# A change to a kernel

A Trainium2 kernel in Tile. Each change is traced through the code before it is run; then its result is given, and at the end why.

## The inputs

From the reference program:

~~~python
D_MODEL = 1024
BATCH = 1
SEQ = 512
DEPTH = 1
DEC_BATCH = 8
DEC_SEQ = 1
PAST_LEN = 4096
PAGE_SIZE = 128
D_CONV_A = D_MODEL
K_A = 3
EXPAND = 2
D_INNER = EXPAND * D_MODEL
HEAD_DIM = 64
N_HEADS = D_INNER // HEAD_DIM
N_GROUPS = 4
HEADS_PER_GROUP = N_HEADS // N_GROUPS
D_STATE = 128
K_B = 4
CHUNK = 128
D_XBC = D_INNER + 2 * N_GROUPS * D_STATE
D_FF = 4 * D_MODEL
EPS = 1e-6
_SECTION_WIDTHS = [D_CONV_A, D_CONV_A, D_CONV_A, D_INNER, D_XBC, N_HEADS, D_MODEL, D_MODEL]
SPLIT_POINTS = [int(v) for v in np.cumsum(_SECTION_WIDTHS)[:-1]]
D_IN_PROJ = int(sum(_SECTION_WIDTHS))
kernel_name = 'hybrid_shortconv_ssd_decoder_step'
_drawn_inputs = setup_inputs
def setup_inputs(seed: int = 0) -> dict:
    key = jax.random.key(seed)
    ks = jax.random.split(key, 32)
    f32 = jnp.float32
    def nrm(k, shape, scale):
        return jax.random.normal(k, shape, f32) * scale
    Ld = DEPTH
    dt0 = jnp.exp(jax.random.uniform(ks[10], (Ld, N_HEADS), f32, math.log(1e-3), math.log(1e-1)))
    return {
        'x_prompt': nrm(ks[0], (BATCH, SEQ, D_MODEL), 1.0),
        'x_sample': nrm(ks[1], (DEC_BATCH, DEC_SEQ, D_MODEL), 1.0),
        'c_prompt': nrm(ks[2], (BATCH, D_MODEL), 1.0),
        'c_sample': nrm(ks[3], (DEC_BATCH, D_MODEL), 1.0),
        'state_shortconv': nrm(ks[4], (Ld, DEC_BATCH, K_A - 1, D_CONV_A), 1.0),
        'state_ssm_conv': nrm(ks[5], (Ld, DEC_BATCH, K_B - 1, D_XBC), 1.0),
        'state_ssm': nrm(ks[6], (Ld, DEC_BATCH, N_HEADS, HEAD_DIM, D_STATE), 0.5),
        'w_ada': nrm(ks[7], (Ld, D_MODEL, 6 * D_MODEL), 0.5 * D_MODEL ** -0.5),
        'b_ada': nrm(ks[8], (Ld, 6 * D_MODEL), 0.02),
        'norm1_g': 1.0 + nrm(ks[9], (Ld, D_MODEL), 0.05),
        'w_in': nrm(ks[11], (Ld, D_MODEL, D_IN_PROJ), D_MODEL ** -0.5),
        'conv_a_w': nrm(ks[12], (Ld, K_A, D_CONV_A), K_A ** -0.5),
        'w_a_out': nrm(ks[13], (Ld, D_CONV_A, D_MODEL), D_CONV_A ** -0.5),
        'conv_b_w': nrm(ks[14], (Ld, K_B, D_XBC), K_B ** -0.5),
        'conv_b_b': nrm(ks[15], (Ld, D_XBC), 0.02),
        'dt_bias': dt0 + jnp.log(-jnp.expm1(-dt0)),
        'a_log': jnp.log(jax.random.uniform(ks[16], (Ld, N_HEADS), f32, 1.0, 16.0)),
        'd_skip': 1.0 + nrm(ks[17], (Ld, N_HEADS), 0.1),
        'ssm_norm_g': 1.0 + nrm(ks[18], (Ld, D_INNER), 0.05),
        'w_b_out': nrm(ks[19], (Ld, D_INNER, D_MODEL), D_INNER ** -0.5),
        'w_o': nrm(ks[20], (Ld, D_MODEL, D_MODEL), D_MODEL ** -0.5),
        'norm2_g': 1.0 + nrm(ks[21], (Ld, D_MODEL), 0.05),
        'w_mlp1': nrm(ks[22], (Ld, D_MODEL, D_FF), D_MODEL ** -0.5),
        'w_mlp2': nrm(ks[23], (Ld, D_FF, D_MODEL), D_FF ** -0.5),
        'norm_f_g': 1.0 + nrm(ks[24], (D_MODEL,), 0.05),
    }
def setup_inputs(seed=0):
    import zlib
    import numpy as np
    out = dict(_drawn_inputs(seed))
    spreads = {}
    factors = {'d_skip': 7.04, 'ssm_norm_g': 6.596, 'norm2_g': 3.544}
    for name, (base, spread) in spreads.items():
        noise = np.random.default_rng([zlib.crc32(name.encode()), seed]).standard_normal(out[name].shape)
        drawn = base * np.exp(spread * noise) if base else spread * noise
        out[name] = __import__('jax').numpy.asarray(drawn.astype(out[name].dtype))
    for name, factor in factors.items():
        out[name] = (out[name] * factor).astype(out[name].dtype)
    return out
~~~

## The kernel

This version passes the check below. Parts that the changes do not touch are left out, as marked.

~~~python
from contextlib import ExitStack
import concourse.bass as bass
import concourse.tile as tile
from concourse import mybir
from concourse._compat import with_exitstack
from concourse.masks import make_identity, make_upper_triangular
F32 = mybir.dt.float32
F32R = mybir.dt.float32r
BF16 = mybir.dt.bfloat16
AF = mybir.ActivationFunctionType
ALU = mybir.AluOpType
AX = mybir.AxisListType
PSUM = bass.MemoryType.PSUM
DRAM = bass.MemoryType.DRAM
P = 128
D = 1024
KT = D // P
NP = 512
NS = 8
T = NP + NS
TH = T // 2
PART = ((256, 520), (0, 256))
PART_C = ((2, 3, 4), (0, 1))
NC = NP // P
NPAIR = 16
NXB = 24
NFF = 32
SLOT = 530
NSLOT = 63
EPS = 1e-6
PLAN = {'silu': [5, 10],
 'decay': [12, 15],
 'decay_from': 2,
 'decay_load': 7,
 'mask': [14, 15],
 'tok': [12, 15],
 'state': [15, 21],
 'out': [19, 25],
 'bc_silu': [7, 7],
 'bc': [12, 12],
 'split': [3, 3],
 'evac': 0,
 'order': {'scan3': 2, 'scan2': 5, 'scan1': 5, 'scan_w': -2, 'scan_m': 5},
 'split2': [0, 1],
 'evac2': 1,
 'ada': [14, 41],
 'ada_load': 10,
 'prep': 6,
 'slice': 12,
 'slice_load': 8,
 'rows': 5,
 'rows_a': 56,
 'ya': 6,
 'square': 6,
 'scale': [25, 38, 46, 55],
 'rstd': 11,
 'rstd_s': 17,
 'dt': [1, 10, 13],
 'u3': 9,
 'make_u2': 6,
 'lo_u2': 4,
 'hm': [1, 3],
 'last': [0, 2]}
C_B, C_C, C_H, C_Z, C_X = 0, 1024, 2048, 3072, 5120
C_DT, C_GA, C_GB = 8192, 8224, 9248
@with_exitstack
def tile_hybrid_step(
    ctx: ExitStack,
    tc: tile.TileContext,
    x_prompt, x_sample, c_prompt, c_sample, state_shortconv, state_ssm_conv, state_ssm,
    w_ada, b_ada, norm1_g, w_in, conv_a_w, w_a_out, conv_b_w, conv_b_b, dt_bias, a_log,
    d_skip, ssm_norm_g, w_b_out, w_o, norm2_g, w_mlp1, w_mlp2, norm_f_g,
    y_prompt, y_sample, nsc_prompt, nbc_prompt, nss_prompt, nsc_sample, nbc_sample, nss_sample,
):
# ... lines 75 to 78 left out
    V, S, G, PE, SY = nc.vector, nc.scalar, nc.gpsimd, nc.tensor, nc.sync
    cp = ctx.enter_context(tc.tile_pool(name="cp", bufs=1))
    wp = ctx.enter_context(tc.tile_pool(name="wp", bufs=3))
    ap = ctx.enter_context(tc.tile_pool(name="ap", bufs=NSLOT))
    sp = ctx.enter_context(tc.tile_pool(name="sp", bufs=4))
    pp = ctx.enter_context(tc.tile_pool(name="pp", bufs=2, space=PSUM))
    dp = ctx.enter_context(tc.tile_pool(name="dp", bufs=1, space=DRAM))
# ... lines 86 to 88 left out
    uid = [0]
    def nm(s):
        uid[0] += 1
        return f"{s}_{uid[0]}"
    def const(shape, name, dtype=F32):
        return cp.tile(shape, dtype, name=name, tag=name)
    def act(name, dtype=F32):
        return ap.tile([P, SLOT], dtype, name=nm(name), tag="act", bufs=NSLOT)
    def pre(name):
        return ap.tile([P, SLOT], F32, name=nm(name), tag="pre", bufs=3)
    def small(shape, name):
        return sp.tile(shape, F32, name=nm(name), tag="small", bufs=4)
    def aux(name):
        return pp.tile([P, 512], F32, name=nm(name), tag="aux", bufs=4)
    def mmtile(name):
        return pp.tile([P, 2, 512], F32, name=nm(name), tag="mm", bufs=2)
    def halves(ap_):
        return ap_.rearrange("p (h c) -> p h c", h=2)
    def chunks(ap_):
        return ap_.rearrange("p (c q) -> p c q", c=NC)
    def tt(out, in0, in1, op):
        V.tensor_tensor(out=out, in0=in0, in1=in1, op=op)
    def stt(out, in0, scalar, in1, op0=ALU.mult, op1=ALU.add):
        V.scalar_tensor_tensor(out=out, in0=in0, scalar=scalar, in1=in1, op0=op0, op1=op1)
    def ts_(out, in0, s1, s2=None, op0=ALU.mult, op1=ALU.add):
        if s2 is None:
            V.tensor_scalar(out=out, in0=in0, scalar1=s1, scalar2=None, op0=op0)
        else:
            V.tensor_scalar(out=out, in0=in0, scalar1=s1, scalar2=s2, op0=op0, op1=op1)
    def a_copy(out, in_, func=AF.Copy, **kw):
        S.activation(out=out, in_=in_, func=func, **kw)
    def mm(out, lhsT, rhs, start=True, stop=True):
        PE.matmul(out, lhsT=lhsT, rhs=rhs, start=start, stop=stop)
    xa = {}
    def load_xa(c, h):
        xa[c, h] = t = act("xa")
        src = x_prompt[c * P:(c + 1) * P] if c < NC else x_sample
        SY.dma_start(out=t[0:P if c < NC else NS, 0:512], in_=src[:, h * 512:(h + 1) * 512])
# ... lines 127 to 129 left out
    SY.dma_start(out=cl[0:2, :], in_=c_prompt.rearrange("r (h n) -> (r h) n", h=2))
    SY.dma_start(out=cl[2:18, :], in_=c_sample.rearrange("r (h n) -> (r h) n", h=2))
# ... lines 132 to 149 left out
        G.dma_start(out=p1[r0:r0 + n * len(keys), :], in_=src)
# ... lines 151 to 153 left out
    G.dma_start(out=p2[0:96, :], in_=conv_b_w[0].rearrange("k (n p) -> (k n) p", p=P))
    ones = const([P, P], "ones")
    G.memset(ones, 1.0)
    tri = const([P, P], "tri")
    make_upper_triangular(nc, tri, val=1.0, diag=True)
    wdt = act("wdt")[:, 0:256].rearrange("p (k n) -> p k n", n=32)
    G.dma_start(out=wdt, in_=w_in[:, C_DT:C_DT + 32].rearrange("(k p) n -> p k n", p=P))
    bc_rows = state_ssm_conv[0].rearrange("b k (t p) -> (b k t) p", p=P)
    G.dma_start(out=pw1[:, 0:384].rearrange("r (g p) -> r g p", p=P),
                in_=bc_rows[0:384].rearrange("(g r) p -> r g p", r=P))
    G.dma_start(out=pw1[0:120, 384:512], in_=bc_rows[384:504])
    G.dma_start(out=stb[0:72, :], in_=bc_rows[504:576])
    G.dma_start(out=sta, in_=state_shortconv[0].rearrange("b k (t p) -> (b k t) p", p=P))
    bias_h = const([P, 32], "bias_h")
    G.dma_start(out=bias_h, in_=dt_bias.partition_broadcast(P).rearrange("q o h -> q (o h)"))
    alog_h = const([P, 32], "alog_h")
    G.dma_start(out=alog_h, in_=a_log.partition_broadcast(P).rearrange("q o h -> q (o h)"))
    dsk_h = const([P, 32], "dsk_h")
    G.dma_start(out=dsk_h, in_=d_skip.partition_broadcast(P).rearrange("q o h -> q (o h)"))
# ... lines 173 to 178 left out
    def load_ada(prms, blk):
        out = {}
        for kq in range(4):
            for prm in prms:
                c0 = D * prm + 256 * blk
                v = out[prm, kq] = act("wa")[:, 0:512].rearrange("p (k n) -> p k n", n=256)
                SY.dma_start(out=v, in_=w_ada[256 * kq:256 * kq + 256, c0:c0 + 256]
                             .rearrange("(k p) n -> p k n", p=P))
        return out
    def ada_block(wt, prms, blk, gkey=None):
# ... lines 189 to 193 left out
        ms = sp.tile([P, P], F32, name=nm("ms"), tag="ms", bufs=2)
        a_copy(ms, ps[:, 0:P])
        def rest():
            ps2 = aux("padt")
            PE.transpose(ps2[:, 0:P], ms, ident)
            view = ps2[:, 0:P].rearrange("p (j r) -> p j r", j=4)
            for i, prm in enumerate(prms):
                m = const([P, 2, 9], f"mod_{prm}_{blk}")
                tt(m, view[:, 2 * i:2 * i + 2, 0:9],
                   par("b_ada", 8 * prm + 2 * blk, 2).unsqueeze(2).to_broadcast([P, 2, 9]), ALU.add)
                if gkey and prm in (1, 4):
                    stt(m, m, 1.0, par(gkey, 2 * blk, 2).unsqueeze(2).to_broadcast([P, 2, 9]), ALU.add, ALU.mult)
                mod[prm, blk] = m
        return rest
    def mp(prm, k):
        return mod[prm, k // 2][:, k % 2, 0:1]
    def msm(prm, k):
        return mod[prm, k // 2][:, k % 2, 1:9]
    wins, tiles, splits, rests = [], {}, {}, []
    hooks, mid, end = {}, 1, 3
    mats = {"in": w_in, "a": w_a_out, "b": w_b_out, "o": w_o, "m1": w_mlp1, "m2": w_mlp2}
    def win(mat, r0, c0, i, xs, evac=None, first=True, last=True, n1=TH):
        wins.append(((mat, r0, c0), i, xs, evac, first, last, n1))
    def load_w(key):
        if key not in tiles:
            mat, r0, c0 = key
            t = wp.tile([P, KT, 256], F32, name=nm("wt"), tag="w", bufs=3)
            SY.dma_start(out=t, in_=mats[mat][r0:r0 + D, c0:c0 + 256].rearrange("(k p) n -> p k n", p=P))
            tiles[key] = t
    def load_half(key, kh):
        mat, r0, c0 = key
        if key not in tiles:
            tiles[key] = wp.tile([P, KT, 256], F32, name=nm("wt"), tag="w", bufs=3)
        SY.dma_start(out=tiles[key][:, 4 * kh:4 * kh + 4, :],
                     in_=mats[mat][r0 + 512 * kh:r0 + 512 * kh + 512, c0:c0 + 256].rearrange("(k p) n -> p k n", p=P))
    def split_half(n, kh):
        key, i = wins[n][0:2]
        if n not in splits:
            splits[n] = [wp.tile([P, KT, P], F32R, name=nm(x), tag=x, bufs=3) for x in ("wh", "wl")]
        (hi, lo), ks = splits[n], slice(4 * kh, 4 * kh + 4)
        src = tiles[key][:, ks, i * P:(i + 1) * P]
        a_copy(hi[:, ks], src)
        tt(lo[:, ks], src, hi.bitcast(F32)[:, ks], ALU.subtract)
    def split_w(n):
        key, i = wins[n][0:2]
        src = tiles[key][:, :, i * P:(i + 1) * P]
        hi = wp.tile([P, KT, P], F32R, name=nm("wh"), tag="wh", bufs=3)
        lo = wp.tile([P, KT, P], F32R, name=nm("wl"), tag="wl", bufs=3)
        a_copy(hi, src)
        splits[n] = (hi, lo)
        def rest():
            tt(lo, src, hi.bitcast(F32), ALU.subtract)
        rests.append(rest)
    def half(ps, h):
        return ps[h] if isinstance(ps, list) else ps[:, h, :]
    def product_part(ps, n, ks, h):
        hi, lo = splits[n]
        xs, first, last = wins[n][2](), *wins[n][4:6]
        c0, c1 = PART[h]
        for k in ks:
            xh, xl = xs[k]
            for i, (w_, x_) in enumerate(((hi, xh), (hi, xl), (lo, xh))):
                mm(ps[:, 0, 0:c1 - c0], w_[:, k, :], x_[:, c0:c1], first and k == 0 and i == 0,
                   last and k == KT - 1 and i == 2)
    def product(ps, n, ks):
        hi, lo = splits[n]
        xs, first, last, n1 = wins[n][2](), *wins[n][4:7]
        for k in ks:
            xh, xl = xs[k]
            for i, (w_, x_) in enumerate(((hi, xh), (hi, xl), (lo, xh))):
                for h in range(2):
                    nh = n1 if h else TH
                    mm(half(ps, h)[:, 0:nh], w_[:, k, :], x_[:, h * TH:h * TH + nh],
                       first and k == 0 and i == 0, last and k == KT - 1 and i == 2)
    def split(v, n=T):
        hi = act("hi", F32R)
        lo = act("lo", F32R)
        a_copy(hi[:, 0:n], v[:, 0:n])
        tt(lo[:, 0:n], v[:, 0:n], hi.bitcast(F32)[:, 0:n], ALU.subtract)
        return hi, lo
    def at(q, w, fn, *args):
        hooks.setdefault(4 * w + q, []).append((fn, args))
    def run(w, q):
        while 4 * w + q in hooks:
            for fn, args in sorted(hooks.pop(4 * w + q), key=lambda h: PLAN["order"].get(h[0].__name__, 0)):
                fn(*args)
    rst = const([P, 11, NXB], "rst")
# ... lines 281 to 286 left out
    ct, btok, cbm = {}, {}, {}
    ys = [None] * NPAIR
    def xbc_evac(ps, w, t):
        raw, cv = act("raw"), act("cv")
# ... lines 291 to 295 left out
        for k in (2, 1, 0):
            stt(cv[:, 3 - k:NP], raw[:, 0:NP - 3 + k], par2[:, 24 * k + t:24 * k + t + 1], cv[:, 3 - k:NP])
        V.tensor_copy(out=rst[:, :, t], in_=raw[:, NP - 3:T])
        xbc[t] = cv
        def finish():
            stt(cv[:, NP:T], raw[:, NP:T], par2[:, 72 + t:73 + t], pb[:, t, :])
            a_copy(cv[:, 0:T], cv[:, 0:T], AF.Silu)
            if t < 16:
                V.tensor_copy(out=xs_all[:, :, t], in_=cv[:, NP:T])
            else:
                g, dst = t % 4, bexp if t < 20 else cexp
                V.tensor_copy(out=dst[:, :, 4 * g:4 * g + 4], in_=cv[:, NP:T].unsqueeze(2).to_broadcast([P, NS, 4]))
        if t < 16:
            e = t % 2
# ... lines 310 to 315 left out
    def bc_group(g):
        bt, ct_ = xbc.pop(16 + g), xbc.pop(20 + g)
        pt, pcb = aux("pbt"), aux("pcb")
        for c in range(NC):
            cs = slice(c * P, (c + 1) * P)
            PE.transpose(pt[:, cs], bt[:, cs], ident)
            mm(pcb[:, cs], bt[:, cs], ct_[:, cs])
        btok[g], cbm[g], ct[g] = act("btok"), act("cbm"), ct_
        a_copy(btok[g][:, 0:NP], pt)
        a_copy(cbm[g][:, 0:NP], pcb)
    scan, acb = {}, {}
    ascr = dp.tile([32, NP], F32, name="ascr", tag="ascr")
    def load_decay(j):
        acb[j] = [act("acb")[:, 0:NP] for _ in range(2)]
        for h in range(2):
            SY.dma_start(out=acb[j][h], in_=ascr[2 * j + h].partition_broadcast(P))
    def scan_w(j):
        st = scan[j] = {}
        pab = acb.pop(j, None)
        if pab is None:
            pab = [aux("pab") for _ in range(2)]
            for h in range(2):
                mm(pab[h], selb[:, 2 * j + h:2 * j + h + 1].to_broadcast([96, P]), at3)
        e2 = st["e2"] = act("e2")
        segs = st["seg"] = [act("seg") for _ in range(2)]
        for h in range(2):
            hd, rows, sv = 2 * j + h, slice(64 * h, 64 * h + 64), chunks(segs[h][:, 0:NP])
            tt(sv, chunks(pab[h]), acs[:, :, hd:hd + 1].to_broadcast([P, NC, P]), ALU.subtract)
            G.affine_select(out=sv, in_=sv, pattern=[[0, NC], [1, P]], compare_op=ALU.is_ge, fill=-1e30,
                            base=0, channel_multiplier=-1)
            a_copy(e2[rows, 0:384], pab[h][rows, P:NP], AF.Exp)
        for h in range(2):
            a_copy(segs[h][:, 0:NP], segs[h][:, 0:NP], AF.Exp)
    def scan_m(j):
        for seg in scan[j]["seg"]:
            tt(seg[:, 0:NP], seg[:, 0:NP], cbm[j // 4][:, 0:NP], ALU.mult)
    def scan1(j):
        hv, xT_, st = slice(2 * j, 2 * j + 2), xbc[j], scan[j]
        ptx = aux("ptx")
        for c in range(NC):
            PE.transpose(ptx[:, c * P:(c + 1) * P], xT_[:, c * P:(c + 1) * P], ident)
        pv = ptx.rearrange("p (c h e) -> p c h e", c=NC, h=2)
        for key, f in (("xdec", dd), ("xdt", dtt)):
            st[key] = act(key)
            tt(st[key][:, 0:NP].rearrange("p (c h e) -> p c h e", c=NC, h=2), pv,
               f[:, 0:NC, hv].unsqueeze(3).to_broadcast([P, NC, 2, 64]), ALU.mult)
    def scan2(j):
        g, st = j // 4, scan[j]
        pst = aux("pst")
        for c in range(NC):
            cs = slice(c * P, (c + 1) * P)
            mm(pst[:, cs], btok[g][:, cs], st["xdec"][:, cs])
        hc = st["hc"] = act("hc")
        a_copy(hc[:, 0:P], pst[:, 0:P])
        for c in range(1, NC):
            for h in range(2):
                a = c * P + h * 64
                stt(hc[:, a:a + 64], hc[:, a - P:a - P + 64], cd[:, c, 2 * j + h:2 * j + h + 1], pst[:, a:a + 64])
    def scan3(j):
        g, st, xT_, sz = j // 4, scan.pop(j), xbc.pop(j), szt.pop(j)
        hc, e2 = st["hc"], st["e2"]
        pyd, pyo = aux("pyd"), aux("pyo")
        for c in range(NC):
            cs = slice(c * P, (c + 1) * P)
            for h in range(2):
                mm(pyd[64 * h:64 * h + 64, cs], st["xdt"][:, c * P + 64 * h:c * P + 64 * h + 64], st["seg"][h][:, cs])
        for c in range(1, NC):
            cs = slice(c * P, (c + 1) * P)
            mm(pyo[:, cs], hc[:, (c - 1) * P:c * P], ct[g][:, cs])
        PE.transpose(pyo[:, 0:P], hc[:, 3 * P:4 * P], ident)
        y = act("y")
        stt(y[:, 0:NP], xT_[:, 0:NP], dcol[:, j:j + 1], pyd)
        tt(e2[:, 0:384], pyo[:, P:NP], e2[:, 0:384], ALU.mult)
        hf = sp.tile([P, P], F32, name=nm("hf"), tag="hf", bufs=2)
        a_copy(hf, pyo[:, 0:P])
        tt(y[:, P:NP], y[:, P:NP], e2[:, 0:384], ALU.add)
        tt(y[:, 0:NP], y[:, 0:NP], sz[:, 0:NP], ALU.mult)
        ys[j] = y
        at(end, cur[0] + 1, lambda: SY.dma_start(
            out=nss_prompt[0, 0, 2 * j:2 * j + 2].rearrange("h p n -> (h p) n"), in_=hf))
    def z_evac(ps, w, j):
        t = act("sz")
        a_copy(halves(t[:, 0:T]), ps[:, :, 0:TH], AF.Silu)
        V.tensor_copy(out=szs[:, j, :], in_=t[:, NP:T])
        szt[j] = t
    cg, acv, ya, yah = {}, {}, {}, []
    def ac_evac(ps, w, k):
        cg[k] = act("cg")
        a_copy(halves(cg[k][:, 0:T]), ps[:, :, 0:TH])
    def ah_evac(ps, w, k):
        m, cv = act("m"), act("acv")
        tt(halves(m[:, 0:T]), ps[:, :, 0:TH], halves(cg.pop(k)[:, 0:T]), ALU.mult)
        acv[k] = cv
        def finish():
            a_copy(cv[:, 0:NP], m[:, 0:NP], AF.Copy, scale=par("ca2", k))
            for kk in (1, 0):
                stt(cv[:, 2 - kk:NP], m[:, 0:NP - 2 + kk], par(f"ca{kk}", k), cv[:, 2 - kk:NP])
            stt(cv[:, NP:T], m[:, NP:T], par("ca2", k), pa[:, k, :])
            V.tensor_copy(out=mst[:, :, k], in_=m[:, NP - 2:T])
        at(end, w + 1, finish)
    def ab_evac(ps, w, k):
        t = ya[k] = acv.pop(k)
        tt(halves(t[:, 0:T]), ps[:, :, 0:TH], halves(t[:, 0:T]), ALU.mult)
    smp = {}
    st_in = state_ssm[0].rearrange("b (j h) p n -> (b j) (h p n)", h=2)
    st_out = nss_sample[0].rearrange("b (j h) p n -> (b j) (h p n)", h=2)
    def sample_prep():
        swk = act("swk")
        smp["x"], smp["b"], smp["c"], smp["y"] = (swk[:, i * P:(i + 1) * P] for i in range(4))
        smp["dec"] = const([P, 2], "sdec")
        a_copy(smp["dec"], sdt[:, 1, :], AF.Exp)
        pq = aux("pq")
        for i, t in enumerate((xs_all, bexp, cexp)):
            PE.transpose(pq[:, i * P:(i + 1) * P], t.rearrange("p b j -> p (b j)"), ident)
        for h in range(2):
            ts_(smp["x"][:, h * 64:(h + 1) * 64], pq[:, h * 64:(h + 1) * 64], sdt[:, 0, h:h + 1])
        V.tensor_copy(out=smp["b"], in_=pq[:, P:2 * P])
        V.tensor_copy(out=smp["c"], in_=pq[:, 2 * P:3 * P])
    def sample_load(q):
        smp[q] = act("hn")
        SY.dma_start(out=smp[q][:, 0:512], in_=st_in[:, q * 512:(q + 1) * 512])
    def sample_slice(q):
        hn, t1 = smp.pop(q), act("t1")
        v3 = lambda t: t[:, 0:512].rearrange("p (e n) -> p e n", n=P)
        tt(v3(t1), smp["x"][:, 4 * q:4 * q + 4].unsqueeze(2).to_broadcast([P, 4, P]),
           smp["b"].unsqueeze(1).to_broadcast([P, 4, P]), ALU.mult)
        stt(hn[:, 0:512], hn[:, 0:512], smp["dec"][:, q // 16:q // 16 + 1], t1[:, 0:512])
        tt(v3(t1), v3(hn), smp["c"].unsqueeze(1).to_broadcast([P, 4, P]), ALU.mult)
        V.tensor_reduce(out=smp["y"][:, 4 * q:4 * q + 4], in_=v3(t1), op=ALU.add, axis=AX.X)
        at(end, cur[0] + 1, lambda: SY.dma_start(out=st_out[:, q * 512:(q + 1) * 512], in_=hn[:, 0:512]))
# ... lines 446 to 454 left out
        V.tensor_reduce(out=ysq, in_=yq.rearrange("p b (g j) -> p g b j", g=4), op=ALU.add, axis=AX.X)
# ... lines 456 to 459 left out
    def conv_states(t0):
        stg = act("stg")
        V.tensor_copy(out=stg[:, 0:88].rearrange("p (r t) -> p r t", t=8), in_=rst[:, :, t0:t0 + 8])
        at(end, cur[0], conv_rows, t0, stg)
    def conv_rows(t0, stg):
        pr = aux("pr")
        PE.transpose(pr[0:88, 0:P], stg[:, 0:88], ident)
        rt = act("rt")
        a_copy(rt[0:88, 0:P], pr[0:88, 0:P])
        def out():
            for r in range(11):
                dst = nbc_prompt[0, 0, r] if r < 3 else nbc_sample[0, r - 3, 2]
                SY.dma_start(out=dst[t0 * P:(t0 + 8) * P].rearrange("(t p) -> t p", p=P),
                             in_=rt[r * 8:r * 8 + 8, 0:P])
        at(end, cur[0] + 1, out)
    def conv_states_a():
        pr = aux("pr")
        PE.transpose(pr[0:80, 0:P], mst.rearrange("p r t -> p (r t)"), ident)
        rt = act("rt")
        a_copy(rt[0:80, 0:P], pr[0:80, 0:P])
        def out():
            for r in range(10):
                dst = nsc_prompt[0, 0, r] if r < 2 else nsc_sample[0, r - 2, 1]
                SY.dma_start(out=dst.rearrange("(t p) -> t p", p=P), in_=rt[r * 8:r * 8 + 8, 0:P])
            SY.dma_start(out=nbc_sample[0, :, 0:2, :], in_=state_ssm_conv[0, :, 1:3, :])
            SY.dma_start(out=nsc_sample[0, :, 0:1, :], in_=state_shortconv[0, :, 1:2, :])
        at(end, cur[0] + 1, out)
    def rstd_small(v, n, r, rows=P):
        q = small([P, n], "q")[0:rows]
        a_copy(r, v, AF.Sqrt)
        V.reciprocal(out=r, in_=r)
        stt(q, r, -0.5, r, ALU.mult, ALU.mult)
        tt(q, q, v, ALU.mult)
        stt(r, q, 1.5, r, ALU.add, ALU.mult)
    def row_means(sqs, inv, v, base=None, cs_=range(5)):
        n, pq = len(sqs), aux("pq")
        for i, sq in enumerate(sqs):
# ... lines 497 to 506 left out
    def rstd_rows(sqs, inv, r):
        v = small([P, 5 * len(sqs)], "v")
        V.memset(v, 1.0)
        row_means(sqs, inv, v)
        rstd_small(v, 5 * len(sqs), r)
    def spread(r, n, i, out):
        prb, prs = aux("prb"), aux("prs")
        for c in range(NC):
            mm(prb[:, c * P:(c + 1) * P], r[:, c * n + i:c * n + i + 1].to_broadcast([P, P]), ident)
        mm(prs[:, 0:NS], r[0:NS, NC * n + i:NC * n + i + 1].to_broadcast([NS, P]), ident[0:NS, 0:NS])
        a_copy(out[:, 0:NP], prb)
        V.tensor_copy(out=out[:, NP:T], in_=prs[:, 0:NS])
    def add_square(acc, t, first, n=T):
        d = acc if first else act("sqt")
        a_copy(d[:, 0:n], t[:, 0:n], AF.Square)
        if not first:
            tt(acc[:, 0:n], acc[:, 0:n], d[:, 0:n], ALU.add)
    grp = {}
    yn = [None] * NPAIR
    def norm_a(g, i):
        if i == 0:
            grp[g] = act("sq")
        for j in (4 * g + 2 * i, 4 * g + 2 * i + 1):
            add_square(grp[g], ys[j], j == 4 * g, NP)
    NR = 4 * T // 20
    rn, vn = const([NR, 20], "rn"), const([NR, 20], "vn")
    nscr = dp.tile([2, 4, T], F32, name="nscr", tag="nscr")
    def norm_r():
        ps, ps_s = aux("pn"), aux("pn")
        for cols, p in ((slice(0, NP), ps), (slice(NP, T), ps_s)):
            for g in range(4):
                mm(p[32 * g:32 * g + 32, 0:cols.stop - cols.start], ones[:, 0:32], grp[g][:, cols])
        vs = act("vs")
        ts_(vs[:, 0:NP], ps, 1.0 / 512, EPS)
        ts_(vs[:, NP:T], ps_s[:, 0:NS], 1.0 / 512, EPS)
        for g in range(4):
            SY.dma_start(out=nscr[0, g:g + 1], in_=vs[32 * g:32 * g + 1, 0:T])
        SY.dma_start(out=vn, in_=nscr[0].rearrange("g t -> (g t)").rearrange("(p n) -> p n", n=20))
    def norm_s():
        rstd_small(vn, 20, rn, NR)
        SY.dma_start(out=nscr[1].rearrange("g t -> (g t)").rearrange("(p n) -> p n", n=20), in_=rn)
        for g in range(4):
            grp[g] = act("rb")
            SY.dma_start(out=grp[g][:, 0:T], in_=nscr[1, g].partition_broadcast(P))
    def norm_c(g, i):
        for j in (4 * g + 2 * i, 4 * g + 2 * i + 1):
            y = ys[j]
            stt(y[:, 0:T], y[:, 0:T], par("ng", j), grp[g][:, 0:T], ALU.mult, ALU.mult)
            yn[j] = split(y)
    ma, gate, mg = {}, {}, []
    gscr = dp.tile([16, P, T], F32, name="gscr", tag="gscr")
    def g_evac(ps, w, k):
        sg = act("sg")
        a_copy(halves(sg[:, 0:T]), ps[:, :, 0:TH], AF.Sigmoid)
        at(end, w + 1, lambda: SY.dma_start(out=gscr[k], in_=sg[:, 0:T]))
    def load_gate(k):
        gate[k] = pre("sgr")
        SY.dma_start(out=gate[k][:, 0:T], in_=gscr[k])
    def ao_evac(ps, w, k):
        ma[k] = act("ma")
        tt(halves(ma[k][:, 0:T]), ps[:, :, 0:TH], halves(gate.pop(k)[:, 0:T]), ALU.mult)
    def bo_evac(ps, w, k):
        s = act("s")
        tt(halves(s[:, 0:T]), ps[:, :, 0:TH], halves(gate.pop(8 + k)[:, 0:T]), ALU.mult)
        tt(s[:, 0:T], s[:, 0:T], ma.pop(k)[:, 0:T], ALU.add)
        mg.append(split(s))
    x2, u2, u3 = [], [], []
    sq2 = {}
    def residual(x_, xo, ps, prm, o):
        t = small([P, NS], "rs")
        tt(t, ps[:, 1, NP - TH:TH], msm(prm, o), ALU.mult)
        tt(t, t, xo[:, NP:T], ALU.add)
        stt(halves(x_[:, 0:T]), ps[:, :, 0:TH], mp(prm, o), halves(xo[:, 0:T]))
        V.tensor_copy(out=x_[:, NP:T], in_=t)
    xrs = {}
    def load_x(k):
        xrs[k] = pre("xr")
        SY.dma_start(out=xrs[k][:, 0:T], in_=xscr[k])
# ... lines 585 to 591 left out
        V.tensor_copy(out=v[:, T:T + 9], in_=mod[3, k // 2][:, k % 2, :])
# ... lines 593 to 598 left out
    def norm2_r():
        rstd_rows([sq2[0]], 1.0 / D, rx)
    def norm2_b():
        sq2[1] = act("rb")
        spread(rx, 1, 0, sq2[1])
    hm = []
    def make_u2(k):
        us, v, hi = small([P, NS], "us"), act("v2"), act("hi", F32R)
        rb, x_ = sq2[1], x2[k]
        gt = G.tensor_tensor
        gt(out=us, in0=x_[:, NP:T], in1=rb[:, NP:T], op=ALU.mult)
        gt(out=us, in0=us, in1=msm(4, k), op=ALU.mult)
        gt(out=v[:, NP:T], in0=us, in1=msm(3, k), op=ALU.add)
        stt(v[:, 0:NP], x_[:, 0:NP], mp(4, k), rb[:, 0:NP], ALU.mult, ALU.mult)
        a_copy(hi[:, 0:NP], v[:, 0:NP], AF.Identity, bias=mp(3, k))
        a_copy(hi[:, NP:T], v[:, NP:T])
        u3.append((v, hi))
    def make_u2_lo(k):
        v, hi = u3[k]
        lo = act("lo", F32R)
        stt(lo[:, 0:NP], v[:, 0:NP], mp(3, k), hi.bitcast(F32)[:, 0:NP], ALU.add, ALU.subtract)
        G.tensor_tensor(out=lo[:, NP:T], in0=v[:, NP:T], in1=hi.bitcast(F32)[:, NP:T], op=ALU.subtract)
        u3[k] = hi, lo
# ... lines 622 to 629 left out
        V.tensor_copy(out=sh, in_=ps[:, 1, TH:TH + 9])
# ... lines 631 to 634 left out
    def m1_square(r):
        hi, lo = act("hi", F32R), act("lo", F32R)
        tt(r[:, 0:T], r[:, 0:T], r[:, 0:T], ALU.mult)
        a_copy(hi[:, 0:T], r[:, 0:T])
        at(PLAN["hm"][1], cur[0], m1_lo, r, hi, lo)
    def m1_lo(r, hi, lo):
        tt(lo[:, 0:T], r[:, 0:T], hi.bitcast(F32)[:, 0:T], ALU.subtract)
        hm.append((hi, lo))
    gbc = []
    def load_g():
        for h in range(2):
            gbc.append(pre("gbc"))
            SY.dma_start(out=gbc[h][:, 0:512], in_=norm_f_g[h * 512:(h + 1) * 512].partition_broadcast(P))
    yo = [[None, None] for _ in range(5)]
    def m2_evac(ps, w, o, half):
        residual(x2[o], x2[o], ps, 5, o)
        if half:
            if o == 0:
                sqf.insert(0, act("sqf"))
            add_square(sqf[0], x2[o], o == 0)
            if o == KT - 2:
                V.memset(vf, 1.0)
                at(end, w + 1, row_means, sqf, 1.0 / D, vf)
            at(mid, w + 1, finish_tile, o)
# ... lines 659 to 661 left out
    def last_evac(ps, h):
        o, (c0, c1) = KT - 1, PART[h]
        x_ = x2[o]
        stt(x_[:, c0:min(c1, NP)], ps[:, 0, 0:min(c1, NP) - c0], mp(5, o), x_[:, c0:min(c1, NP)])
        if not h:
            t = small([P, NS], "rs")
            tt(t, ps[:, 0, NP - c0:T - c0], msm(5, o), ALU.mult)
            tt(x_[:, NP:T], t, x_[:, NP:T], ALU.add)
            sqf.insert(0, act("sqf"))
        a_copy(sqf[0][:, c0:c1], x_[:, c0:c1], AF.Square)
    def last_rstd(h):
        cs = PART_C[h]
        row_means(sqf[0:1], 1.0 / D, vf, vf, cs)
        a, b = cs[0], cs[-1] + 1
        rstd_small(vf[:, a:b], b - a, rf[:, a:b])
    def last_out(h):
        for c in PART_C[h]:
            n = P if c < NC else NS
            for g in range(2):
                t = yo[c][g][0:n, 0:512]
                if g == 0:
                    ts_(t, t, rf[0:n, c:c + 1])
                else:
                    a_copy(t, t, AF.Copy, scale=rf[0:n, c:c + 1])
                dst = y_prompt[0, c * P:(c + 1) * P] if c < NC else y_sample.rearrange("b l d -> (b l) d")
                SY.dma_start(out=dst[:, g * 512:(g + 1) * 512], in_=t)
    def finish_tile(o, cs=range(5)):
        h, i = o // 4, o % 4
        if i == 0:
            for c in range(5):
                yo[c][h] = act("yo")
        pt, pts = aux("pt"), aux("pts")
        for c in cs:
            if c < NC:
# ... lines 696 to 700 left out
            src = pt[:, c * P:(c + 1) * P] if c < NC else pts[0:NS, 0:P]
            tt(yo[c][h][0:n, i * P:(i + 1) * P], src, gbc[h][0:n, i * P:(i + 1) * P], ALU.mult)
    u = []
    U = lambda: u
    def in_pair(c0, evac, *keys):
        for i in range(2):
            win("in", 0, c0, i, U, lambda ps, w, i=i: evac(ps, w, keys[i]))
    def bc_pairs(g):
        in_pair(C_X + 2048 + g * P, xbc_evac, 16 + g, 17 + g)
        in_pair(C_X + 2560 + g * P, xbc_evac, 20 + g, 21 + g)
    for i in range(8):
        if i % 4 == 0:
            bc_pairs(i // 2)
        for e in range(2):
            at(PLAN["decay"][e], len(wins), scan_w, 2 * i + e)
            if 2 * i + e >= PLAN["decay_from"]:
                at(PLAN["decay"][e] - PLAN["decay_load"], len(wins), load_decay, 2 * i + e)
            at(PLAN["mask"][e], len(wins), scan_m, 2 * i + e)
        in_pair(C_X + 256 * i, xbc_evac, 2 * i, 2 * i + 1)
        in_pair(C_Z + 256 * i, z_evac, 2 * i, 2 * i + 1)
    W_A = len(wins)
    for q in range(4):
        for c0, evac in ((C_C, ac_evac), (C_H, ah_evac), (C_B, ab_evac)):
            in_pair(c0 + 256 * q, evac, 2 * q, 2 * q + 1)
    W_GA = len(wins)
    for q in range(4):
        in_pair(C_GA + 256 * q, g_evac, 2 * q, 2 * q + 1)
    W_GB = len(wins)
    for q in range(4):
        in_pair(C_GB + 256 * q, g_evac, 8 + 2 * q, 9 + 2 * q)
    W_AO = len(wins)
    for k in range(KT):
        win("a", 0, 256 * (k // 2), k % 2, lambda: yah, lambda ps, w, k=k: ao_evac(ps, w, k))
    W_BO = len(wins)
    for k in range(KT):
        for a in range(2):
            win("b", D * a, 256 * (k // 2), k % 2, lambda a=a: yn[8 * a:8 * a + 8],
                (lambda ps, w, k=k: bo_evac(ps, w, k)) if a else None, a == 0, a == 1)
    W_WO = len(wins)
    for k in range(KT):
        win("o", 0, 256 * (k // 2), k % 2, lambda: mg, lambda ps, w, k=k: wo_evac(ps, w, k))
    W_M = len(wins)
    W_U3 = W_M + PLAN["u3"]
    for hf_ in range(2):
        for q in range(16):
            late = len(wins) >= W_U3
            win("m1", 0, 2048 * hf_ + 256 * (q // 2), q % 2, lambda v=u3 if late else u2: v, m1_evac,
                n1=TH if late else SLOT - TH)
        for k in range(KT):
            for a in range(2):
                win("m2", 2048 * hf_ + D * a, 256 * (k // 2), k % 2, lambda a=a, h=hf_: hm[16 * h + 8 * a:16 * h + 8 * a + 8],
                    (lambda ps, w, k=k, h=hf_: m2_evac(ps, w, k, h)) if a else None, a == 0, a == 1)
    NW = len(wins)
    def split_ya(k):
        yah.append(split(ya.pop(k)))
    ada_w = {}
    def ada_load(prms, k):
        ada_w[prms, k] = []
        for prm in prms:
            for i in range(2):
                t = act("wa")
                SY.dma_start(out=t[:, 0:512], in_=w_ada[k * P:(k + 1) * P, D * prm + 512 * i:D * prm + 512 * i + 512])
                ada_w[prms, k].append(t)
    def ada_step(prms, k):
        if k == 0:
            ada_w[prms] = aux("pada")
        ps = ada_w[prms]
        for j, t in enumerate(ada_w.pop((prms, k))):
            mm(ps[32 * j:32 * j + 32, :], cT[:, k, :], t[:, 0:512], k == 0, k == KT - 1)
        if k == KT - 1:
            ms = act("ms")
            a_copy(ms[:, 0:512], ps)
            at(mid, cur[0] + 1, ada_finish, prms, ms)
# ... lines 774 to 823 left out
    def loads_to(n):
        while state["load"] < len(load_order) and firsts[load_order[state["load"]]] <= n:
            load_w(load_order[state["load"]])
            state["load"] += 1
    def splits_to(n, whole=True):
        while state["split"] < NW and state["split"] <= n:
            split_w(state["split"])
            state["split"] += 1
        while whole and rests:
            rests.pop(0)()
# ... lines 834 to 845 left out
    def x_square(c, h):
        n = P if c < NC else NS
        a_copy(junk[0:n, 0:512], xa[c, h][0:n, 0:512], AF.Square, accum_out=ssq[0:n, c, h:h + 1])
# ... lines 849 to 856 left out
    def x_tile(k):
        px = aux("px")
        for c in range(NC):
            PE.transpose(px[:, c * P:(c + 1) * P], xa[c, k // 4][:, (k % 4) * P:(k % 4 + 1) * P], ident)
        xT.append(act("xT"))
        V.tensor_copy(out=xT[k][:, 0:NP], in_=px)
# ... lines 863 to 865 left out
    for k in range(4):
        x_tile(k)
    pc = aux("pc")
    for k in range(4):
        PE.transpose(pc[:, k * 32:k * 32 + 18], cl[:, k * P:(k + 1) * P], ident[0:18, 0:18])
    V.tensor_copy(out=cT[:, :, 0:9].rearrange("p (h k) r -> p k r h", h=2),
                  in_=pc[:, 0:P].rearrange("p (k x) -> p k x", x=32)[:, :, 0:18].rearrange("p k (r h) -> p k r h", h=2))
    pxs = aux("pxs")
    for k in range(KT):
        PE.transpose(pxs[:, k * NS:(k + 1) * NS], xa[4, k // 4][0:NS, (k % 4) * P:(k % 4 + 1) * P],
                     ident[0:NS, 0:NS])
    V.tensor_copy(out=xss, in_=pxs[:, 0:KT * NS].rearrange("p (k n) -> p k n", n=NS))
    for k in range(4, 6):
        x_tile(k)
    def par(key, i, n=1):
        return par1[:, P1[key] + i:P1[key] + i + n]
    ssum = const([P, 5], "ssum")
    tt(ssum, ssq[:, :, 0], ssq[:, :, 1], ALU.add)
    rst1 = const([P, 5], "rst1")
    ts_(ssum, ssum, 1.0 / D, EPS)
    rstd_small(ssum, 5, rst1)
    for k in range(6, KT):
        x_tile(k)
    prb, prs = aux("prb"), aux("prs")
    for c in range(NC):
        mm(prb[:, c * P:(c + 1) * P], rst1[:, c:c + 1].to_broadcast([P, P]), ident)
    mm(prs[:, 0:NS], rst1[0:NS, 4:5].to_broadcast([NS, P]), ident[0:NS, 0:NS])
    rb1 = act("rb1")
    xns = const([P, KT, NS], "xns")
    V.tensor_copy(out=rb1[:, 0:NP], in_=prb)
    tt(xns, xss, prs[:, 0:NS].unsqueeze(1).to_broadcast([P, KT, NS]), ALU.mult)
    for k in range(KT):
        V.tensor_copy(out=xT[k][:, NP:T], in_=xss[:, k, :])
    sel = const([96, 32], "sel")
    selb = const([96, 32], "selb", BF16)
    for q in range(3):
        V.tensor_copy(out=sel[32 * q:32 * q + 32, :], in_=ident[32 * q:32 * q + 32, 32 * q:32 * q + 32])
    V.tensor_copy(out=selb, in_=sel)
    ppar = aux("ppar")
    PE.transpose(ppar[:, 0:P], p1, ident)
    PE.transpose(ppar[:, P:P + 96], p2[0:96, :], ident[0:96, 0:96])
    V.tensor_copy(out=par1, in_=ppar[:, 0:P])
    V.tensor_copy(out=par2, in_=ppar[:, P:P + 96])
    xr = []
    def norm_x(b):
        for k in range(2 * b, 2 * b + 2):
            xr.append(act("xr"))
            tt(xr[k][:, 0:NP], xT[k][:, 0:NP], rb1[:, 0:NP], ALU.mult)
    def make_u(b):
        us = small([P, 2, NS], "us")
        vs = [act("v") for _ in range(2)]
        for i in range(2):
            k = 2 * b + i
            hi, lo = act("hi", F32R), act("lo", F32R)
            a_copy(hi[:, 0:NP], xr[k][:, 0:NP], AF.Identity, scale=mp(1, k), bias=mp(0, k))
            ts_(vs[i][:, 0:NP], xr[k][:, 0:NP], mp(1, k), mp(0, k))
            if i == 0:
                tt(us, xns[:, 2 * b:2 * b + 2, :], mod[1, b][:, :, 1:9], ALU.mult)
                tt(us, us, mod[0, b][:, :, 1:9], ALU.add)
            a_copy(hi[:, NP:T], us[:, i, :])
            tt(lo[:, 0:NP], vs[i][:, 0:NP], hi.bitcast(F32)[:, 0:NP], ALU.subtract)
            tt(lo[:, NP:T], us[:, i, :], hi.bitcast(F32)[:, NP:T], ALU.subtract)
            u.append((hi, lo))
    pb = const([P, NXB, NS], "pb")
    pa = const([P, KT, NS], "pa")
    def cached_rows():
        ps, ps1 = aux("pcs"), aux("pcs")
        for g in range(4):
            n = P if g < 3 else 120
# ... lines 935 to 942 left out
        for k in range(3):
            w_ = par2[:, 24 * k:24 * k + 24].unsqueeze(1)
            dst = tmp if k else pbv
            tt(dst[:, 0:7, :], v7[:, :, k, :], w_.to_broadcast([P, 7, NXB]), ALU.mult)
            tt(dst[:, 7:8, :], v1[:, :, k, :], w_, ALU.mult)
            if k:
                tt(pbv, pbv, tmp, ALU.add)
        tt(pbv, pbv, par("cbb", 0, 24).unsqueeze(1).to_broadcast([P, NS, NXB]), ALU.add)
        tmp = tmp[:, :, 0:KT]
        for k in range(2):
            tt(tmp if k else pav, va[:, :, k, :], par(f"ca{k}", 0, 8).unsqueeze(1).to_broadcast([P, NS, KT]), ALU.mult)
        tt(pav, pav, tmp, ALU.add)
    xscr = dp.tile([KT, P, T], F32, name="xscr", tag="xscr")
    start_ps = [mmtile("ps"), mmtile("ps"), [aux("ps") for _ in range(2)]]
    def start_product(n, b):
        product(start_ps[n], n, (2 * b, 2 * b + 1))
    def start_ada(b):
        return ada_block(ada_w.pop((A1, b)), A1, b, "n1")
    def keep_warm(n):
        pw = aux("pw")
        for _ in range(n):
            mm(pw[:, 0:P], ident, ident)
    norm_x(0)
    for n in range(2):
# ... lines 967 to 981 left out
    for b in range(1, 4):
        start_product(0, b)
        rest = start_ada(b + 1) if b < 3 else None
        start_product(1, b)
        if rest:
# ... lines 987 to 992 left out
    for k in range(KT):
        SY.dma_start(out=xscr[k], in_=xT[k][:, 0:T])
    for i in range(2):
        src = wdt[:, 4 * i:4 * i + 4, :]
        a_copy(wd[i][:, :, 0:32], src)
        tt(wd[i][:, :, 32:64], src, wd[i].bitcast(F32)[:, :, 0:32], ALU.subtract)
    pdt = [aux("pdt") for _ in range(2)]
    for k in range(KT):
        for i in range(2):
            for h in range(2):
                mm(pdt[h][:, 0:TH], wd[k // 4][:, k % 4, :], u[k][i][:, h * TH:(h + 1) * TH],
                   k == 0 and i == 0, k == KT - 1 and i == 1)
    dcol = const([P, NPAIR], "dcol")
    V.tensor_copy(out=dcol[0:64, :], in_=dsk_h[0:64, 0:32:2])
    V.tensor_copy(out=dcol[64:P, :], in_=dsk_h[64:P, 1:32:2])
    NH = 160
    dtf = dtt.rearrange("p c h -> p (c h)")
    da = const([P, 5, 32], "da")
    acs = const([P, NC, 32], "acs")
    dd = const([P, NC, 32], "dd")
    cd = const([P, NC, 32], "cd")
    at3 = const([96, 512], "at3", BF16)
    sdt = const([P, 2, 2], "sdt")
    dsb = act("dsb")
    def dt_a():
        for h in range(2):
            a_copy(dsb[0:64, h * TH:(h + 1) * TH], pdt[h][0:64, 0:TH])
    def dt_b():
        pdd = aux("pdd")
        for c in range(5):
            n = P if c < NC else NS
            mm(pdd[0:n, c * 32:(c + 1) * 32], dsb[0:64, c * P:c * P + n], sel[0:64, :])
        tt(dtt[:, 0:NC, :], pdd[:, 0:P].rearrange("p (c h) -> p c h", h=32),
           bias_h.unsqueeze(1).to_broadcast([P, NC, 32]), ALU.add)
        tt(dtt[0:NS, NC, :], pdd[0:NS, P:NH], bias_h[0:NS, :], ALU.add)
        sm = act("sm")
        e_, s_, q_ = (sm[:, i * NH:(i + 1) * NH] for i in range(3))
        na = const([P, 32], "na")
        smp["na"], smp["e"] = na, e_
        a_copy(e_, dtf, AF.Abs)
        a_copy(e_, e_, AF.Exp, scale=-1.0)
        a_copy(na, alog_h, AF.Exp)
        ts_(s_, e_, 1.0, 2.0)
        V.reciprocal(out=s_, in_=s_)
        ts_(na, na, -1.0)
        gt = G.tensor_tensor
        gt(out=s_, in0=s_, in1=e_, op=ALU.mult)
        gt(out=q_, in0=s_, in1=s_, op=ALU.mult)
        G.tensor_scalar(out=e_, in0=q_, scalar1=2.0 / 17, scalar2=2.0 / 15, op0=ALU.mult, op1=ALU.add)
        for d in (13, 11, 9, 7, 5, 3, 1):
            gt(out=e_, in0=e_, in1=q_, op=ALU.mult)
            G.tensor_scalar(out=e_, in0=e_, scalar1=2.0 / d, scalar2=None, op0=ALU.add)
        gt(out=e_, in0=e_, in1=s_, op=ALU.mult)
    def dt_b2():
        na, e_ = smp.pop("na"), smp.pop("e")
        stt(dtf, dtf, 0.0, e_, ALU.max, ALU.add)
        tt(da, dtt, na.unsqueeze(1).to_broadcast([P, 5, 32]), ALU.mult)
        da3 = act("da3")[:, 0:384].rearrange("p (c r h) -> p c r h", r=3, h=32)
        V.tensor_copy(out=da3, in_=da[:, 0:NC, :].unsqueeze(2).to_broadcast([P, NC, 3, 32]))
        smp["da3"] = da3
        dscr = dp.tile([2, NS, 32], F32, name="dscr", tag="dscr")
        SY.dma_start(out=dscr[0], in_=dtt[0:NS, NC, :])
        SY.dma_start(out=dscr[1], in_=da[0:NS, NC, :])
        for i in range(2):
            SY.dma_start(out=sdt[:, i, :], in_=dscr[i].rearrange("b (j h) -> (b j) h", h=2))
    def dt_c():
        pac, pat3 = aux("pac"), aux("pat3")
        da_ = da[:, 0:NC, :].rearrange("p c h -> p (c h)")
        mm(pac[:, 0:P], tri, da_)
        mm(pac[:, P:2 * P], ones, da_)
        da3 = smp.pop("da3")
        for c in range(NC):
            mm(pat3[0:96, c * P:(c + 1) * P], da3[:, c].rearrange("p r h -> p (r h)"), tri)
        acf, ddf = acs.rearrange("p c h -> p (c h)"), dd.rearrange("p c h -> p (c h)")
        a_copy(acf, pac[:, 0:P])
        tt(ddf, pac[:, P:2 * P], acf, ALU.subtract)
        a_copy(ddf, ddf, AF.Exp)
        tt(ddf, ddf, dtf[:, 0:P], ALU.mult)
        a_copy(cd.rearrange("p c h -> p (c h)"), pac[:, P:2 * P], AF.Exp)
        a0, a1 = (act("a3")[0:96, 0:512] for _ in range(2))
        b0, b1 = (ap.tile([96, 512], BF16, name=nm("b3"), tag="act", bufs=NSLOT) for _ in range(2))
        a_copy(b0, pat3[0:96, :])
        at_ = act("at")
        a_copy(at_[0:32, 0:NP], pat3[0:32, :])
        SY.dma_start(out=ascr, in_=at_[0:32, 0:NP])
        tt(a0, pat3[0:96, :], b0, ALU.subtract)
        a_copy(b1, a0)
        tt(a1, a0, b1, ALU.subtract)
        V.tensor_copy(out=at3[0:32, :], in_=b0[0:32, :])
        V.tensor_copy(out=at3[32:64, :], in_=b1[32:64, :])
        V.tensor_copy(out=at3[64:96, :], in_=a1[64:96, :])
    for q, f in zip(PLAN["dt"], (dt_b, dt_b2, dt_c)):
        at(q, 3, f)
    ps_of = dict(enumerate(start_ps))
    for n in range(2):
        wins[n][3](ps_of.pop(n), n)
        splits_to(3 + n)
    dt_a()
    for n in range(3, NW - 2):
        cur[0] = n
        loads_to(n + 6)
        early = n < 40
        for q in range(4):
            if q == (1 if n == W_M + 1 else PLAN["evac" if early else "evac2"]) and wins[n - 1][3]:
                wins[n - 1][3](ps_of.pop(n - 1), n - 1)
            if q in PLAN["split" if early else "split2"]:
                splits_to(n + 2, q == PLAN["split" if early else "split2"][1])
            if q == 0:
                ps_of[n] = mmtile("ps") if wins[n][4] else ps_of.pop(n - 1)
            product(ps_of[n], n, (2 * q, 2 * q + 1))
            for w in ([2, 3] if n == 3 and q == mid else [1, 2, 3] if n == 3 and q == end else [n]):
                run(w, q)
    cur[0] = NW - 2
    splits_to(NW - 1)
    wins[NW - 3][3](ps_of.pop(NW - 3), NW - 3)
    for h in range(2):
        ps = mmtile("ps")
# ... lines 1110 to 1122 left out
_INS = ['x_prompt', 'x_sample', 'c_prompt', 'c_sample', 'state_shortconv', 'state_ssm_conv', 'state_ssm',
        'w_ada', 'b_ada', 'norm1_g', 'w_in', 'conv_a_w', 'w_a_out', 'conv_b_w', 'conv_b_b', 'dt_bias', 'a_log',
        'd_skip', 'ssm_norm_g', 'w_b_out', 'w_o', 'norm2_g', 'w_mlp1', 'w_mlp2', 'norm_f_g']
_OUTS = [((1, 512, 1024), 'float32'), ((8, 1, 1024), 'float32'), ((1, 1, 2, 1024), 'float32'),
         ((1, 1, 3, 3072), 'float32'), ((1, 1, 32, 64, 128), 'float32'), ((1, 8, 2, 1024), 'float32'),
         ((1, 8, 3, 3072), 'float32'), ((1, 8, 32, 64, 128), 'float32')]
def kernel(**inputs):
    import numpy as _np
    import concourse.bacc as _bacc
    import concourse.tile as _tile
    from concourse import mybir as _mybir
    from concourse.bass_utils import run_bass_kernel_spmd as _run
    nc = _bacc.Bacc("TRN2", target_bir_lowering=False, num_devices=1)
    arrays, args = {}, []
    for name in _INS:
        a = _np.ascontiguousarray(inputs[name])
        arrays[f"in_{name}_dram"] = a
        args.append(nc.dram_tensor(f"in_{name}_dram", a.shape, _mybir.dt.from_np(a.dtype), kind="ExternalInput").ap())
    for i, (shape, dtype) in enumerate(_OUTS):
        dt = _mybir.dt.from_np(_np.dtype(dtype))
        args.append(nc.dram_tensor(f"out_{i}_dram", shape, dt, kind="ExternalOutput").ap())
# ... lines 1144 to 1148 left out
~~~

## The check

Each version is built for the chip and then run in the instruction-level simulator with its race detector on. The run must end, and the outputs must be finite and agree with the reference within bounds. A version can fail by a data race, a semaphore race, a deadlock, NaN or inf, wrong values, a read of memory that it has not written, or a refusal by the build. The simulator fills memory that was never written with NaN and refuses most reads of bytes that still belong to an earlier tile. Tile gives a tile its slot at its first write; tiles of one tag take their slots in the order in which the code first writes them, while other ready work may be reordered; a deadlock over slots is found when the kernel is built.

## Change 1, to the kernel above

~~~diff
--- before.py
+++ after.py
@@ -30,8 +30,7 @@
 EPS = 1e-6
 PLAN = {'silu': [5, 10],
  'decay': [12, 15],
- 'decay_from': 2,
- 'decay_load': 7,
+ 'decay_load': 5,
  'mask': [14, 15],
  'tok': [12, 15],
  'state': [15, 21],
@@ -55,7 +54,7 @@
  'scale': [25, 38, 46, 55],
  'rstd': 11,
  'rstd_s': 17,
- 'dt': [1, 10, 13],
+ 'dt': [1, 4, 11],
  'u3': 9,
  'make_u2': 6,
  'lo_u2': 4,
@@ -331,11 +330,7 @@
             SY.dma_start(out=acb[j][h], in_=ascr[2 * j + h].partition_broadcast(P))
     def scan_w(j):
         st = scan[j] = {}
-        pab = acb.pop(j, None)
-        if pab is None:
-            pab = [aux("pab") for _ in range(2)]
-            for h in range(2):
-                mm(pab[h], selb[:, 2 * j + h:2 * j + h + 1].to_broadcast([96, P]), at3)
+        pab = acb.pop(j)
         e2 = st["e2"] = act("e2")
         segs = st["seg"] = [act("seg") for _ in range(2)]
         for h in range(2):
@@ -713,8 +708,7 @@
             bc_pairs(i // 2)
         for e in range(2):
             at(PLAN["decay"][e], len(wins), scan_w, 2 * i + e)
-            if 2 * i + e >= PLAN["decay_from"]:
-                at(PLAN["decay"][e] - PLAN["decay_load"], len(wins), load_decay, 2 * i + e)
+            at(PLAN["decay"][e] - PLAN["decay_load"], len(wins), load_decay, 2 * i + e)
             at(PLAN["mask"][e], len(wins), scan_m, 2 * i + e)
         in_pair(C_X + 256 * i, xbc_evac, 2 * i, 2 * i + 1)
         in_pair(C_Z + 256 * i, z_evac, 2 * i, 2 * i + 1)
@@ -897,10 +891,8 @@
     for k in range(KT):
         V.tensor_copy(out=xT[k][:, NP:T], in_=xss[:, k, :])
     sel = const([96, 32], "sel")
-    selb = const([96, 32], "selb", BF16)
     for q in range(3):
         V.tensor_copy(out=sel[32 * q:32 * q + 32, :], in_=ident[32 * q:32 * q + 32, 32 * q:32 * q + 32])
-    V.tensor_copy(out=selb, in_=sel)
     ppar = aux("ppar")
     PE.transpose(ppar[:, 0:P], p1, ident)
     PE.transpose(ppar[:, P:P + 96], p2[0:96, :], ident[0:96, 0:96])
@@ -1011,7 +1003,6 @@
     acs = const([P, NC, 32], "acs")
     dd = const([P, NC, 32], "dd")
     cd = const([P, NC, 32], "cd")
-    at3 = const([96, 512], "at3", BF16)
     sdt = const([P, 2, 2], "sdt")
     dsb = act("dsb")
     def dt_a():
@@ -1028,59 +1019,44 @@
         sm = act("sm")
         e_, s_, q_ = (sm[:, i * NH:(i + 1) * NH] for i in range(3))
         na = const([P, 32], "na")
-        smp["na"], smp["e"] = na, e_
+        smp["na"], smp["e"], smp["s"], smp["q"] = na, e_, s_, q_
         a_copy(e_, dtf, AF.Abs)
         a_copy(e_, e_, AF.Exp, scale=-1.0)
         a_copy(na, alog_h, AF.Exp)
         ts_(s_, e_, 1.0, 2.0)
         V.reciprocal(out=s_, in_=s_)
         ts_(na, na, -1.0)
-        gt = G.tensor_tensor
-        gt(out=s_, in0=s_, in1=e_, op=ALU.mult)
-        gt(out=q_, in0=s_, in1=s_, op=ALU.mult)
-        G.tensor_scalar(out=e_, in0=q_, scalar1=2.0 / 17, scalar2=2.0 / 15, op0=ALU.mult, op1=ALU.add)
-        for d in (13, 11, 9, 7, 5, 3, 1):
-            gt(out=e_, in0=e_, in1=q_, op=ALU.mult)
-            G.tensor_scalar(out=e_, in0=e_, scalar1=2.0 / d, scalar2=None, op0=ALU.add)
-        gt(out=e_, in0=e_, in1=s_, op=ALU.mult)
     def dt_b2():
-        na, e_ = smp.pop("na"), smp.pop("e")
+        na, e_, s_, q_ = (smp.pop(x) for x in ("na", "e", "s", "q"))
+        tt(s_, s_, e_, ALU.mult)
+        tt(q_, s_, s_, ALU.mult)
+        ts_(e_, q_, 2.0 / 17)
+        for d in (15, 13, 11, 9, 7, 5, 3):
+            stt(e_, e_, 2.0 / d, q_, ALU.add, ALU.mult)
+        stt(e_, e_, 2.0, s_, ALU.add, ALU.mult)
         stt(dtf, dtf, 0.0, e_, ALU.max, ALU.add)
         tt(da, dtt, na.unsqueeze(1).to_broadcast([P, 5, 32]), ALU.mult)
-        da3 = act("da3")[:, 0:384].rearrange("p (c r h) -> p c r h", r=3, h=32)
-        V.tensor_copy(out=da3, in_=da[:, 0:NC, :].unsqueeze(2).to_broadcast([P, NC, 3, 32]))
-        smp["da3"] = da3
         dscr = dp.tile([2, NS, 32], F32, name="dscr", tag="dscr")
         SY.dma_start(out=dscr[0], in_=dtt[0:NS, NC, :])
         SY.dma_start(out=dscr[1], in_=da[0:NS, NC, :])
         for i in range(2):
             SY.dma_start(out=sdt[:, i, :], in_=dscr[i].rearrange("b (j h) -> (b j) h", h=2))
     def dt_c():
-        pac, pat3 = aux("pac"), aux("pat3")
+        pac, pat = aux("pac"), aux("pat")
         da_ = da[:, 0:NC, :].rearrange("p c h -> p (c h)")
         mm(pac[:, 0:P], tri, da_)
         mm(pac[:, P:2 * P], ones, da_)
-        da3 = smp.pop("da3")
         for c in range(NC):
-            mm(pat3[0:96, c * P:(c + 1) * P], da3[:, c].rearrange("p r h -> p (r h)"), tri)
+            mm(pat[0:32, c * P:(c + 1) * P], da[:, c, :], tri)
+        at_ = act("at")
+        a_copy(at_[0:32, 0:NP], pat[0:32, :])
+        SY.dma_start(out=ascr, in_=at_[0:32, 0:NP])
         acf, ddf = acs.rearrange("p c h -> p (c h)"), dd.rearrange("p c h -> p (c h)")
         a_copy(acf, pac[:, 0:P])
         tt(ddf, pac[:, P:2 * P], acf, ALU.subtract)
         a_copy(ddf, ddf, AF.Exp)
         tt(ddf, ddf, dtf[:, 0:P], ALU.mult)
         a_copy(cd.rearrange("p c h -> p (c h)"), pac[:, P:2 * P], AF.Exp)
-        a0, a1 = (act("a3")[0:96, 0:512] for _ in range(2))
-        b0, b1 = (ap.tile([96, 512], BF16, name=nm("b3"), tag="act", bufs=NSLOT) for _ in range(2))
-        a_copy(b0, pat3[0:96, :])
-        at_ = act("at")
-        a_copy(at_[0:32, 0:NP], pat3[0:32, :])
-        SY.dma_start(out=ascr, in_=at_[0:32, 0:NP])
-        tt(a0, pat3[0:96, :], b0, ALU.subtract)
-        a_copy(b1, a0)
-        tt(a1, a0, b1, ALU.subtract)
-        V.tensor_copy(out=at3[0:32, :], in_=b0[0:32, :])
-        V.tensor_copy(out=at3[32:64, :], in_=b1[32:64, :])
-        V.tensor_copy(out=at3[64:96, :], in_=a1[64:96, :])
     for q, f in zip(PLAN["dt"], (dt_b, dt_b2, dt_c)):
         at(q, 3, f)
     ps_of = dict(enumerate(start_ps))
~~~

### Trace

1. The hunks, in order.
   - PLAN: `decay_from` goes, `decay_load` goes from 7 to 5, and `dt` goes from [1, 10, 13] to [1, 4, 11]. `decay_load` and `dt` touch hook keys only.
   - `scan_w`: the fallback goes (two `aux` PSUM tiles and a matmul from `selb` and `at3`), leaving `pab = acb.pop(j)`.
   - Hook registration: `load_decay` is now registered for all 16 pairs, 0 and 1 included.
   - `selb` and `at3` constants (pool `cp`, BF16) are removed.
   - `dt_b` / `dt_b2`: the log series moves from G to V in another nesting. `s` and `q` pass through `smp`, and `da3` (tag `act`) goes.
   - `dt_c`: `pat3[0:96]` becomes `pat[0:32]` with `lhsT=da[:, c, :]`. `at_` and the store to `ascr` move earlier. The two `a3` tiles, the two `b3` tiles and the `at3` copies go.

2. Removed names. `selb` was read only in the fallback of `scan_w`. `at3` was read there and written in `dt_c`. `decay_from` was read only in the registration. All printed users are gone in the same diff. `sel` stays and is still read by `dt_b`. Nothing printed dangles, and PSUM tag `aux` (4 buffers) sees fewer tiles.

3. The series in `dt_b2`.
   - Old: e = 2/17·q + 2/15, then e = e·q + 2/d for d = 13, ..., 1, then e·s.
   - New: e = 2/17·q, then e = (e + 2/d)·q for d = 15, ..., 3, then (e + 2)·s.
   - First trip: (2q/17 + 2/15)·q. The old first trip is (2q/17 + 2/15)·q + 2/13, and the new one adds 2/13 on trip two. The last trip, d = 3, leaves (... + 2/3)·q, and the final line adds 2, which is 2/1, and multiplies by s. The polynomials are equal.
   - `ts_(e_, q_, 2.0 / 17)` takes the `s2 is None` branch with mult.
   - `stt(e_, e_, 2.0 / d, q_, ALU.add, ALU.mult)` is (in0 + scalar)·in1. All operands are fp32 SBUF starting at partition 0, so no two inputs start in different quadrants.

4. Who writes `s_`, `q_` and `e_` before `dt_b2` reads them? `dt_b` writes `s_` by `ts_(s_, e_, 1.0, 2.0)` and the reciprocal. `q_` is first written in `dt_b2` by `tt(q_, s_, s_, ALU.mult)`. The keys "s" and "q" in `smp` clash with no printed key ("x", "b", "c", "y", "dec", "na", "e" and integers). The width is 3·160 = 480 columns, inside the slot of 530. The same-engine chain on V does need semaphores, since the Trainium skill's VectorE page says that the DRAIN does not make a read after write safe. The tile dependencies supply them.

5. The matmul in `dt_c`. `da[:, c, :]` is [128, 32] and `tri` is [128, 128], so the output is [32, 128] in `pat[0:32, c*128:(c+1)*128]`. Four chunks fill 512 fp32, one bank. Each matmul has start=True over its own columns and no group stays open across another, so clearing the bank's bits harms nothing. `a_copy(at_[0:32, 0:NP], pat[0:32, :])` reads only written rows. The store fills all of `ascr` [32, 512].

6. Hook keys. `at(q, w, fn)` appends to `hooks[4 * w + q]`. The dt hooks are registered with w = 3:
   - `dt_b`: 12 + 1 = 13.
   - `dt_b2`: 12 + 4 = 16.
   - `dt_c`: 12 + 11 = 23.
   Before the change `dt_c` was at 12 + 13 = 25.

7. Keys of the loads. For i = 0, `bc_pairs(0)` calls `in_pair` twice, two windows each, so `len(wins)` is 4.
   - `scan_w(0)`: 16 + 12 = 28. `load_decay(0)`: 16 + 12 − 5 = 23.
   - `scan_w(1)`: 16 + 15 = 31. `load_decay(1)`: 16 + 15 − 5 = 26.
   - Middle trip i = 4: four windows per i give 4 + 16 = 20, plus four from `bc_pairs(2)`, so 24. `load_decay(8)`: 96 + 7 = 103.
   - Last trip i = 7: `len(wins)` = 24 + 12 = 36, so `load_decay(15)`: 144 + 10 = 154, before `scan_w(15)` at 159.
   Every pop in `scan_w` finds its key, so no KeyError arises.

8. `load_decay(0)` and `dt_c` share key 23, window 5, q = 3. Which runs first? `run` executes `sorted(hooks.pop(4 * w + q), key=lambda h: PLAN["order"].get(h[0].__name__, 0))`. The order table names only scan3, scan2, scan1, scan_w and scan_m. Both `load_decay` and `dt_c` get 0. Python's sort is stable, so the registration order decides.

9. Registration order. The `for i in range(8)` loop with `at(PLAN["decay"][e] - PLAN["decay_load"], len(wins), load_decay, 2 * i + e)` executes while the window list is built, well above the x tiles. `for q, f in zip(PLAN["dt"], (dt_b, dt_b2, dt_c)): at(q, 3, f)` executes much later, just before `ps_of`. So the list at key 23 holds `load_decay(0)` ahead of `dt_c`. Omitted lines may add further hooks, but adding entries does not swap these two.

10. Does anything write `ascr` earlier? The only printed writer is `SY.dma_start(out=ascr, in_=at_[0:32, 0:NP])` in `dt_c`. When `load_decay(0)` emits `SY.dma_start(out=acb[j][h], in_=ascr[2 * j + h].partition_broadcast(P))` for rows 0 and 1, no write to `ascr` has been traced. Dependencies come from the tile's access history, so these reads get no edge from a writer. The later store is ordered after them as a write after a read. That rules out a race and fixes the wrong order: the read always comes first. Both DMAs also sit on the SY queue, load first.

11. In the previous version the earliest load was j = 2: 4·8 + 12 − 7 = 37 against `dt_c` at 25, and pairs 0 and 1 used the fallback. The new `load_decay(1)` at 26 follows 23 and is sound. Only pair 0 is broken.

12. What follows from the unwritten read? `ascr` is a DRAM tile with no bytes written, holding the NaN fill. Its rows land in `acb[0]`, and `scan_w(0)` would subtract `acs` and exponentiate NaN, so `seg` and `e2` of heads 0 and 1 would be NaN. The read itself comes first. The builder could also object to a tile that is read with no earlier write.

13. Remaining places. `dt_b2` at 16 comes before `dt_c` at 23, and `sdt` is loaded earlier than before. `btok` and `cbm` are untouched. The `act` tag loses `da3`, two `a3` and two `b3`, and gains two `acb` each for j = 0 and 1, while shorter load distances hold `acb` for less time. No growth is seen there.

14. Weighing. The series, the matmul shapes and the removed names are sound. The certain fault is the tie at key 23: `load_decay(0)` precedes `dt_c` and reads `ascr` rows 0 and 1 before anything has written them, on every schedule. The forecast is a read of memory never written. NaN on the way is the alternative form, if the DRAM read itself is let through, and a refusal by the builder is less likely.

Verdict before the run: it reads memory that it has not written, or goes out of bounds (chance of passing: 3 in 100).

### Result

The version produced NaN or inf.

~~~text
NonfiniteError: ascr_147 has 65536 nan elements, 100%
~~~

## Why change 1 failed

Another version passed the same check. Against the failing version:

~~~diff
--- before.py
+++ after.py
@@ -54,7 +54,7 @@
  'scale': [25, 38, 46, 55],
  'rstd': 11,
  'rstd_s': 17,
- 'dt': [1, 4, 11],
+ 'dt': [1, 3, 10],
  'u3': 9,
  'make_u2': 6,
  'lo_u2': 4,
~~~

`load_decay(0)` reads DRAM tile `ascr` before its only printed writer, `SY.dma_start(out=ascr, in_=at_[0:32, 0:NP])` in `dt_c`, has been traced. With 'decay_load' 5 its key is 4·4 + 12 − 5 = 23, and 'dt' [1, 4, 11] puts `dt_c` at 4·3 + 11 = 23 too. `run` sorts by `PLAN["order"].get(h[0].__name__, 0)`, which is 0 for both. The sort is stable, and the window loop registers the load long before the dt loop registers `dt_c`. So the read is emitted first and no dependency can make it wait for a later write.

The message counts 65536 NaN elements, which is 128·512: one row of `ascr` spread by `partition_broadcast(P)`. The whole tile has only 32·512 = 16384. The message does not name the instruction, but pair 0 is very likely, since `load_decay(1)` at 26 follows the write.

Before the change, pairs 0 and 1 took the fallback from `at3`, and the first load stood at 37 against `dt_c` at 25. The repair line `'dt': [1, 3, 10]` puts `dt_c` at 22, so the write precedes the read: a cure, not a silencing. By the code a chip would load stale DRAM bytes as the decay of heads 0 and 1, giving wrong values (not run). The deciding rule comes from the code: equal keys with equal sort values run in registration order.

The trace in hindsight. The cause forecast was right; the message reports it as NaN, the form step 14 called "the alternative form". Steps 6 to 9 decided it: the shared key 23, the equal sort value 0 and the earlier registration. Step 10 added that no writer of `ascr` had been traced. Recounted, the keys 23, 26, 28, 31, 103, 154, 159, 37 and 25 all hold. The result settles the doubt of step 12: the build accepted the unwritten DRAM read, and the NaN fill was caught at it. Step 9 allowed for left-out hooks, which cannot swap the two entries. The passing version's order, 22 before 23, agrees with the finding.

To carry over. When hook offsets are moved and a fallback for the first pairs is removed, compute the key of the earliest load against the key of its writer; on a tie, follow the sort value and then the registration order.
